# Two-layer transformer: stick-breaking then biased softmax attention, dense FFN, MoE

A Trainium2 kernel in Tile, and a series of changes to it. Each change is traced through the code, then its result is given.

Weights stream from HBM over the sync queue into `raw` tiles, which ScalarE and VectorE split into high and low F32R halves in `stream`, and `mm3` and `turned` multiply the halves on TensorE into eight fixed PSUM banks. Layer 0 runs `stick` attention and a dense FFN; layer 1 runs `soft` attention with a relative-position bias and then eight experts with the top two chosen per token. The bias is computed once as `rb` times `oh`, negated into `rv`, stored in the DRAM tile `rv_d`, and read back per head pair by `bias_tile`; `soft` adds it to negated scores, takes the minimum and exponentiates, so `BIG` marks a masked key. Semaphores follow from the tiles that each instruction reads and writes, and `behind` adds issue-order edges only.

## The inputs

The reference program's inputs, by name, type and shape:

~~~text
x: float32 [1, 256, 1024]
w_qkv: float32 [2, 1024, 3072]
w_o: float32 [2, 1024, 1024]
mixer_norm: float32 [2, 1024]
ffn_norm: float32 [2, 1024]
rel_bias: float32 [32, 16]
w1: float32 [1, 1024, 2816]
w3: float32 [1, 1024, 2816]
w2: float32 [1, 2816, 1024]
router: float32 [1, 1024, 8]
e_w1: float32 [1, 8, 1024, 3584]
e_w3: float32 [1, 8, 1024, 3584]
e_w2: float32 [1, 8, 3584, 1024]
final_norm: float32 [1024]
~~~

## The kernel

This version passes the check below. Parts that the changes do not touch are left out, as marked.

~~~python
import collections
import math
from contextlib import ExitStack
import concourse.bass as bass
import concourse.tile as tile
from concourse import mybir
from concourse.bass import ds
from concourse._compat import with_exitstack
F32 = mybir.dt.float32
F32R = mybir.dt.float32r
BF16 = mybir.dt.bfloat16
AF = mybir.ActivationFunctionType
ALU = mybir.AluOpType
PSUM = bass.MemoryType.PSUM
P = 128
D = 1024
S = 256
NB = S // P
NC = D // P
NH = 16
DH = 64
DFF = 2816
NE = 8
DFE = 3584
FC = 512
EPS = 1e-6
BIG = 1e30
N_BUCKETS = 32
MAX_DISTANCE = 128
RING = 9
RING1, RING2, RING3 = 1, 4, 3
GRAN = 2048
HALF = GRAN // 2
NV = 384
WARM = 6
WARMS = 1, 1, 1
MIDDLE = 6
PUMPS = (7, 7), (7, 7), (7, 7), (7, 7), (2, 3), (2, 3), (1, 3), (2, 2), (2, 2)
@with_exitstack
def block_kernel(ctx: ExitStack, tc: tile.TileContext, x, w_qkv, w_o, mixer_norm, ffn_norm,
                 rel_bias, w1, w3, w2, router, e_w1, e_w3, e_w2, final_norm, onehot, out):
    nc = tc.nc
    nc.scalar.preload_act_table_set("natural_log_exp_and_others")
    const = ctx.enter_context(tc.tile_pool(name="const", bufs=1))
    ring = ctx.enter_context(tc.tile_pool(name="ring", bufs=RING))
    split = ctx.enter_context(tc.tile_pool(name="split", bufs=4))
    act = ctx.enter_context(tc.tile_pool(name="act", bufs=1))
    small = ctx.enter_context(tc.tile_pool(name="small", bufs=2))
    psp = ctx.enter_context(tc.tile_pool(name="psp", bufs=1, space=PSUM))
    dramp = ctx.enter_context(tc.tile_pool(name="dramp", bufs=1, space=bass.MemoryType.DRAM))
    bank = [psp.tile([P, FC], F32, name=f"bank{i}") for i in range(8)]
    jobs = []
    def cols(w, f0, fn, nk=4):
        v = w.rearrange("(c p) f -> p c f", p=P)
        for c in range(0, NC, nk):
            jobs.append((v[:, c:c + nk, f0:f0 + fn], nk, fn))
    def rows(w, f0, fn):
        v = w[f0:f0 + fn].rearrange("(p j) d -> p j d", p=P)
        for j in range(0, fn // P, 2):
            jobs.append((v[:, j:j + 2], 2, D))
    def orows(w, r0, n=FC):
        v = w[r0:r0 + n].rearrange("(c p) d -> p c d", p=P)
        for j in range(0, n // P, 2):
            jobs.append((v[:, j:j + 2], 2, D))
    fcs = [(0, DFF % FC)] + [(f, FC) for f in range(DFF % FC, DFF, FC)]
    ecs = [(f, min(FC, DFE - f)) for f in range(0, DFE, FC)]
    for layer in range(2):
        for g in range(2):
            for part in range(3):
                cols(w_qkv[layer], part * D + g * FC, FC, 2 if (layer, g, part) == (0, 0, 0) else 4)
        for g in range(2):
            orows(w_o[layer], g * 512)
        if layer == 0:
            for i, (f0, fn) in enumerate(fcs):
                cols(w1[0], f0, fn, 4 if fn == FC else 8)
# ... lines 76 to 91 left out
    def behind(*pairs):
        for a, b in pairs:
            if b is not None:
                tc.add_manual_dep(a.ins, b.ins.name,
                                  mybir.DependencyInfo(mybir.DependencyClass.NoSync,
                                                       mybir.DependencyReason.DATA),
                                  reason="issue order")
# ... lines 99 to 101 left out
    def more_ring(name, n, side=None):
        pool = tc.tile_pool(name=name, bufs=n, side=side, reuse_waits="tile")
        slots_of.extendleft([ctx.enter_context(pool)] * n)
        load_ahead()
    def load_next():
        src, nk, fn = jobs[n_loaded[0]]
        pool = slots_of.popleft()
        slots_of.append(pool)
        t = pool.tile([P, GRAN], F32, name="raw")
        nc.sync.dma_start(t[:, :nk * fn].rearrange("p (c f) -> p c f", f=fn), src)
        loaded.append(t)
        n_loaded[0] += 1
    def load_ahead():
        while n_loaded[0] < min(n_used[0] + len(slots_of), len(jobs)):
            load_next()
    def stream(n, g=None, hold=(None, None), free=2):
        got = taken = 0
        while got < n:
# ... lines 120 to 124 left out
            for c0 in range(0, nk, k):
                wh = split.tile([P, HALF], F32R, name="wh")
                wl = split.tile([P, HALF], F32R, name="wl")
                m = k * fn
                src = t[:, c0 * fn:c0 * fn + m]
                if g is None:
                    i0 = nc.scalar.activation(wh[:, :m], src, AF.Copy)
                    i1 = nc.vector.tensor_sub(wl[:, :m], src, wh[:, :m].bitcast(F32))
                    if taken >= free:
                        behind((i0, hold[0]), (i1, hold[1]))
                else:
                    for c in range(k):
                        cs = slice(c * fn, (c + 1) * fn)
                        gc = gcol[:, g, got + c0 + c:got + c0 + c + 1]
                        i0 = nc.scalar.activation(wh[:, cs], src[:, cs], AF.Copy, scale=gc)
                        i1 = nc.vector.scalar_tensor_tensor(
                            wl[:, cs], src[:, cs], gc, wh[:, cs].bitcast(F32), op0=ALU.mult,
                            op1=ALU.subtract)
                        if taken >= free:
# ... lines 144 to 150 left out
    def mm3(ps, s, m, start, stop):
        i0 = nc.tensor.matmul(ps, s[0], m[0], start=start, stop=False)
        nc.tensor.matmul(ps, s[0], m[1], start=False, stop=False)
        i1 = nc.tensor.matmul(ps, s[1], m[0], start=False, stop=stop)
        return i0, i1
    def split_out(src, h, l):
        return (nc.scalar.activation(h, src, AF.Copy),
                nc.vector.tensor_sub(l, src, h.bitcast(F32)))
    ht = [act.tile([P, D], F32, name=f"h{b}") for b in range(NB)]
    op = ctx.enter_context(tc.tile_pool(name="op", bufs=1))
    oh_t, ol_t = (op.tile([P, NC, S], F32R, name=n, bufs=1) for n in ("oh_t", "ol_t"))
    xpool = ExitStack()
    xp = xpool.enter_context(tc.tile_pool(name="xp", bufs=1, side="right"))
    layer0 = ExitStack()
    op0 = layer0.enter_context(tc.tile_pool(name="op0", bufs=2))
    grow = op0.tile([4 * NC, P], F32, name="grow", bufs=1)
    nc.scalar.dma_start(grow[:2 * NC], mixer_norm.rearrange("l (c p) -> (l c) p", p=P))
    nc.scalar.dma_start(grow[2 * NC:], ffn_norm.rearrange("l (c p) -> (l c) p", p=P))
    for b in range(NB):
        for hs in (slice(0, FC), slice(FC, D)):
            nc.sync.dma_start(ht[b][:, hs], x[0, b * P:(b + 1) * P, hs])
        load_next()
    ones = const.tile([P, P], BF16, name="ones")
    nc.vector.memset(ones, 1.0)
    def warm(n, ps, after=None):
        i0 = after
        for _ in range(n):
            i0 = nc.tensor.matmul(ps, ones, ones.unsqueeze(1).to_broadcast([P, 4, P]),
                                  start=True, stop=True)
            behind((i0, after))
        return i0
    warm(WARM, bank[6])
    ident = const.tile([P, P], F32, name="ident")
    nc.gpsimd.memset(ident, 0.0)
    nc.gpsimd.affine_select(out=ident, in_=ident, compare_op=ALU.not_equal, fill=1.0, base=0,
                            pattern=[[-1, P]], channel_multiplier=1)
    warm(4, bank[6], nc.tensor.transpose(bank[7][:, :4 * NC], grow, ident[:4 * NC, :4 * NC]))
    gcol = const.tile([P, 4, NC], F32, name="gcol")
    nc.vector.tensor_copy(gcol.rearrange("p n c -> p (n c)"), bank[7][:, :4 * NC])
    mhalf = const.tile([P, 1], F32, name="mhalf")
    nc.gpsimd.memset(mhalf, -0.5)
    stri = const.tile([P, P], BF16, name="stri")
    nc.gpsimd.memset(stri, 1.0)
    nc.gpsimd.affine_select(out=stri, in_=stri, compare_op=ALU.is_gt, fill=0.0, base=0,
                            pattern=[[1, P]], channel_multiplier=-1)
    iota = const.tile([P, P], BF16, name="iota")
    nc.gpsimd.iota(iota, pattern=[[1, P]], base=1, channel_multiplier=0,
                   allow_small_or_imprecise_dtypes=True)
    before = const.tile([P, NE, NE], BF16, name="before")
    nc.gpsimd.memset(before, 1.0)
    nc.gpsimd.affine_select(out=before, in_=before, compare_op=ALU.is_gt, fill=0.0, base=0,
                            pattern=[[1, NE], [-1, NE]], channel_multiplier=0)
    rv_d = dramp.tile([NH, P, NV], F32, name="rv_d")
    rb = op0.tile([N_BUCKETS, NH], F32, name="rb", bufs=1)
    nc.gpsimd.dma_start(rb, rel_bias)
    oh = op0.tile([N_BUCKETS, S], F32, name="oh", bufs=1)
    nc.gpsimd.dma_start(oh, onehot)
    rv = op0.tile([NH, NV], F32, name="rv", bufs=1)
    nc.gpsimd.memset(rv[:, S:], BIG)
    def bias_rows():
        nc.tensor.matmul(bank[7][:NH, :S], rb, oh, start=True, stop=True)
        nc.vector.tensor_scalar(rv[:, :S], bank[7][:NH, :S], -1.0, None, op0=ALU.mult)
    def bias_tile(pool, h0, n):
        t = pool.tile([P, n, S], F32, name="bias")
        src = bass.AP(tensor=rv_d.tensor, offset=rv_d.offset + h0 * P * NV + P - 1,
                      ap=[[NV - 1, P], [P * NV, n], [1, S]])
        nc.gpsimd.dma_start(t, src)
        return t
    hn = [act.tile([P, D], F32, name=f"hn{b}") for b in range(NB)]
    x_h = xp.tile([P, NB, NC, P], F32R, name="x_h")
    x_l = xp.tile([P, NB, NC, P], F32R, name="x_l")
    xh, xl = ([t[:, b] for b in range(NB)] for t in (x_h, x_l))
    rms = [[const.tile([P, 1], F32, name=f"rms{n}{b}") for b in range(NB)] for n in range(4)]
    def rnorm(b, n):
        ss = small.tile([P, 1], F32, name="ss")
        tmp = sp[1][:, :D] if n == 3 else hn[b]
        i0 = nc.scalar.activation(tmp, ht[b], AF.Square, accum_out=ss)
        ms = small.tile([P, 1], F32, name="ms")
        nc.vector.tensor_scalar(ms, ss, 1.0 / D, EPS, op0=ALU.mult, op1=ALU.add)
        nc.gpsimd.tensor_tensor(rms[n][b], ms, mhalf, op=ALU.pow)
        return i0
    turned_last = [None]
    def turn(b, i):
        ps = bank[3 + 2 * b + i]
        for c in range(4):
            turned_last[0] = nc.tensor.transpose(ps[:, c * P:(c + 1) * P],
                                ht[b][:, (4 * i + c) * P:(4 * i + c + 1) * P], ident)
        return ps
    def norm_t(b, n, rms_too=True):
        for i in range(2):
            i0, i1 = split_out(turn(b, i),
                               xh[b][:, 4 * i:4 * i + 4].rearrange("p c t -> p (c t)"),
                               xl[b][:, 4 * i:4 * i + 4].rearrange("p c t -> p (c t)"))
        if rms_too:
            behind((rnorm(b, n), i0))
        return i0, i1
    def xs(b, c):
        return xh[b][:, c], xl[b][:, c]
    def rms_row(pool, n, ps):
        for b in range(NB):
            nc.tensor.matmul(ps[:, b * P:(b + 1) * P], rms[n][b].to_broadcast([P, P]), ident,
                             start=b == 0, stop=b == NB - 1, skip_group_check=True)
        t = pool.tile([P, S], F32, name="rms_row", bufs=1)
        nc.scalar.activation(t, ps[:, :S], AF.Copy)
        return t
    def turned(ps, c, w):
        for m in range(4):
            to = ps[m // 2].rearrange("p (m b t) -> p m b t", b=NB, t=P)[:, m % 2]
            ms = slice(m * P, (m + 1) * P)
            for i, (a, z) in enumerate(((0, x_h), (0, x_l), (1, x_h))):
                nc.tensor.matmul(to, w[a][:, ms], z[:, :, c], start=c + i + m % 2 == 0,
                                 stop=c == NC - 1 and m % 2 == 1 and i == 2,
                                 skip_group_check=True)
            if m % 2:
                yield
    def attention(layer, hold, bias, early, late, mid, then):
        first, pools = ExitStack(), ExitStack()
        gp = first.enter_context(tc.tile_pool(name=f"gp{layer}", bufs=1, side="right"))
        wp = pools.enter_context(tc.tile_pool(name=f"wp{layer}", bufs=2))
# ... lines 270 to 273 left out
        if not layer:
            identb = wp.tile([P, P], BF16, name="identb", bufs=1)
            nc.vector.tensor_copy(identb, ident)
            maskb = wp.tile([P, P], BF16, name="maskb", bufs=1)
            nc.gpsimd.memset(maskb, 0.0)
            nc.gpsimd.affine_select(out=maskb, in_=maskb, compare_op=ALU.is_gt, fill=-BIG, base=0,
                                    pattern=[[1, P]], channel_multiplier=-1)
            tri = wp.tile([P, P], F32, name="tri", bufs=1)
            nc.gpsimd.memset(tri, -1.0)
            nc.gpsimd.affine_select(out=tri, in_=tri, compare_op=ALU.is_ge, fill=0.0, base=0,
                                    pattern=[[-1, P]], channel_multiplier=1)
            ntri = wp.tile([P, P], F32R, name="ntri", bufs=1)
            nc.vector.tensor_copy(ntri, tri)
            nones = wp.tile([P, P], F32R, name="nones", bufs=1)
            nc.vector.tensor_scalar(nones, ones, -1.0, None, op0=ALU.mult)
        def project(g, part, banks=(0, 1)):
            if part == 2:
                t = (wp if g else gp).tile([P, NB, FC], F32, name="v", bufs=1)
                vv[g] = t
            else:
                t = (wp if g else gp).tile([P, 4, S], F32, name="qT" if part == 0 else "kT", bufs=1)
                (qT, kT)[part][g] = t
            ps = [bank[i] for i in banks]
            if part < 2 and (g, part) != (0, 0):
                for c, w in enumerate(stream(NC, layer)):
                    yield from turned(ps, c, w)
                for i in range(2):
                    nc.vector.scalar_tensor_tensor(
                        t[:, 2 * i:2 * i + 2], ps[i].rearrange("p (m t) -> p m t", t=S),
                        qs if part == 0 else 1.0,
                        row.unsqueeze(1).to_broadcast([P, 2, S]), op0=ALU.mult, op1=ALU.mult)
                return
            if (g, part) == (0, 0):
# ... lines 307 to 318 left out
            if part == 2:
                nc.scalar.activation(t[:, 0], ps[0], AF.Copy, scale=rs[0])
                nc.vector.tensor_scalar(t[:, 1], ps[1], rs[1], None, op0=ALU.mult)
                return
            nat = [wp.tile([P, FC], F32, name="nat") for _ in range(NB)]
            nc.scalar.activation(nat[0], ps[0], AF.Copy, scale=rs[0])
            nc.vector.tensor_scalar(nat[1], ps[1], rs[1], None, op0=ALU.mult)
            for b in range(NB):
                for i in range(4):
                    nc.tensor.transpose(bank[2][:, i * P:(i + 1) * P],
                                        nat[b][:, i * P:(i + 1) * P], ident)
                nc.vector.tensor_scalar(t[:, :, b * P:(b + 1) * P],
                                        bank[2].rearrange("p (i t) -> p i t", t=P), qs, None,
                                        op0=ALU.mult)
        rot = [0]
        def next_bank(p=0):
            rot[0] += 1
            if layer:
                return bank[(3, 4, 5)[rot[0] % 3]]
            if p < 6:
                return bank[(3, 4, 5, 7)[(rot[0] - 1) % 4]]
            return bank[(3, 4, 5, 3)[(rot[0] - 1) % 4]]
        halves = (0, DH)
        def values(p, ws):
            g, pr = divmod(p, 4)
            ops = bank[6]
            for kb in range(2):
                for o, wT in zip(halves, ws):
                    j0 = pr * P + o
                    nc.tensor.matmul(ops[o:o + DH, kb * P:S], vv[g][:, kb, j0:j0 + DH],
                                     wT[:, kb * S:kb * P + S], start=kb == 0, stop=kb == 1)
            split_out(ops[:, :S], oh_t[:, p], ol_t[:, p])
        def stick(p):
# ... lines 352 to 365 left out
            parts = []
            for z in zs:
                t = wp.tile([P, 3 * P], F32, name="t", bufs=3)
                nc.scalar.activation(t, z, AF.Abs)
                nc.scalar.activation(t, t, AF.Exp, scale=-1.0)
                nc.scalar.activation(t, t, AF.Ln, bias=1.0)
                nc.vector.scalar_tensor_tensor(t, z, 0.0, t, op0=ALU.max, op1=ALU.add)
                sh = wp.tile([P, 3 * P], F32R, name="sh", bufs=3)
                sl = wp.tile([P, 3 * P], F32R, name="sl", bufs=3)
                nc.vector.tensor_copy(sh, t)
                nc.vector.tensor_sub(sl, t, sh.bitcast(F32))
                parts.append((sl, sh))
            yield
            ws = []
            for z, part in zip(zs, parts):
                for i, s in enumerate(part):
                    nc.tensor.matmul(z, ntri, s, start=False, stop=False, skip_group_check=True)
                    nc.tensor.matmul(z[:, P:S], nones, s[:, S:], start=False, stop=i == 1,
                                     skip_group_check=True)
                wT = wp.tile([P, 3 * P], F32, name="wT", bufs=3)
                nc.scalar.activation(wT, z, AF.Exp)
                ws.append(wT)
            yield
            values(p, ws)
        def soft(p):
            g, pr = divmod(p, 4)
            zs = [next_bank()[:, :3 * P] for _ in halves]
            qk = [(qT[g][o:o + DH, pr], kT[g][o:o + DH, pr]) for o in halves]
            bt = bias(wp, p)
            for z, (q, k) in zip(zs, qk):
                nc.tensor.matmul(z[:, :P], q[:, :P], k[:, :P], start=True, stop=False,
                                 skip_group_check=True)
            for z, (q, k) in zip(zs, qk):
                nc.tensor.matmul(z[:, P:], q[:, P:], k, start=False, stop=True,
                                 skip_group_check=True)
            spans = ((slice(0, P), slice(P, S)), (slice(P, 3 * P), slice(0, S)))
            ss = []
            for m, z in enumerate(zs):
                s = wp.tile([P, 3 * P], F32, name="t", bufs=4)
                mn = small.tile([P, 2], F32, name="mn", bufs=4)
                sm = small.tile([P, 2], F32, name="sm", bufs=4)
                rs = small.tile([P, 2], F32, name="rsm", bufs=4)
                for b, (cs, js) in enumerate(spans):
                    nc.vector.tensor_tensor_reduce(
                        out=s[:, cs], in0=z[:, cs], in1=bt[:, m, js], scale=1.0, scalar=3e38,
                        op0=ALU.add, op1=ALU.min, accum_out=mn[:, b:b + 1])
                    nc.scalar.activation(s[:, cs], s[:, cs], AF.Exp, bias=mn[:, b:b + 1],
                                         scale=-1.0, accum_out=sm[:, b:b + 1])
                nc.vector.reciprocal(rs, sm)
                for b, (cs, js) in enumerate(spans):
                    nc.vector.tensor_scalar(s[:, cs], s[:, cs], rs[:, b:b + 1], None, op0=ALU.mult)
                ss.append(s)
            yield
            ws = []
            for s in ss:
                pt = next_bank()[:, :3 * P]
                for i in range(3):
                    nc.tensor.transpose(pt[:, i * P:(i + 1) * P], s[:, i * P:(i + 1) * P], ident)
                wT = wp.tile([P, 3 * P], F32, name="wT", bufs=3)
                nc.scalar.activation(wT, pt, AF.Copy)
                ws.append(wT)
            yield
            values(p, ws)
        def w_out(g):
            def part(b, i, w):
                pr = g * 4 + i
                first = None
                for half in range(2):
                    i0, i1 = mm3(acc[b][half],
                        (oh_t[:, pr, b * P:(b + 1) * P], ol_t[:, pr, b * P:(b + 1) * P]),
                        tuple(a[:, half * FC:(half + 1) * FC] for a in w), pr == 0, pr == NC - 1)
                    first = first or i0
                return first, i1
            if g == 0:
                for i, w in enumerate(stream(4)):
                    for b in range(NB):
                        part(b, i, w)
                        yield
                return
            ws = stream(4)
            for i in range(2):
                w = next(ws)
                for b in range(NB):
                    part(b, i, w)
                    yield
            ws = list(ws)
            for b in range(NB):
                for i in range(2):
                    first, final = part(b, i + 2, ws[i])
# ... lines 455 to 461 left out
        def chain(*gens):
            for x in gens:
                yield from x()
# ... lines 465 to 474 left out
        def pump(f, n):
            for _ in range(n):
                next(f, None)
        head = soft if layer else stick
        running = {}
        np = NH // 2
        for s in range(np + 1):
            f = fill0 if s < 6 else fill1 if s < np else fill2
# ... lines 483 to 504 left out
    def gate_mul(t, p1, p3, n, rs=None):
        if rs is None:
            nc.scalar.activation(t[:, :n], p1[:, :n], AF.Silu)
            nc.vector.tensor_mul(t[:, :n], t[:, :n], p3[:, :n])
        else:
            nc.scalar.activation(t[:, :n], p1[:, :n], AF.Silu, scale=rs)
            nc.vector.scalar_tensor_tensor(t[:, :n], p3[:, :n], rs, t[:, :n], op0=ALU.mult,
                                           op1=ALU.mult)
        return t
    def hid_t(t, n, ps, a, c, apart=True):
        k = n // P
        tv = t[:, :n].rearrange("p (f j) -> p j f" if apart else "p (j f) -> p j f", j=k)
        for j in range(k):
            nc.tensor.transpose(ps[:, j * P:(j + 1) * P], tv[:, j], ident)
        split_out(ps[:, :n], a[:, :n], c[:, :n])
        return [(a[:, j * P:(j + 1) * P], c[:, j * P:(j + 1) * P]) for j in range(k)]
    def down(ps, hT, j, w, start, stop):
        for half in range(2):
            mm3(ps[half], hT[j], tuple(a[:, half * FC:(half + 1) * FC] for a in w),
                start and j == 0, stop and j == len(hT) - 1)
    def dense_ffn(pool, hold, then):
        y = [[bank[0], bank[1]], [bank[2], bank[7]]]
        pend = None
        last = len(fcs) - 1
        for i, (f0, n) in enumerate(fcs):
            if i == 0:
                for k in range(2):
                    ws = list(stream(NC, 2, hold[0]) if k == 0 else stream(NC, 2, hold[1], 0))
                    for b in range(NB):
                        for c, w in enumerate(ws):
                            mm3(bank[3 + k + 2 * b][:, :n], xs(b, c), w, c == 0, c == NC - 1)
                row = rms_row(pool, 2, bank[7])
                hid = [gate_mul(pool.tile([P, FC], F32, name="hid"), bank[3 + 2 * b],
                                bank[4 + 2 * b], n, rms[2][b]) for b in range(NB)]
                hT = [hid_t(hid[b], n, y[b][0], pool.tile([P, FC], F32R, name="hth"),
                            pool.tile([P, FC], F32R, name="htl"), False) for b in range(NB)]
            else:
                for k in range(2):
                    for c, w in enumerate(stream(NC, 2)):
                        for _ in turned((bank[3 + 2 * k], bank[4 + 2 * k]), c, w):
                            pass
                rows2 = row.unsqueeze(1).to_broadcast([P, 2, S])
                hT = [[], []]
                for m in range(2):
                    u = [pool.tile([P, FC], F32, name="hid") for _ in range(2)]
                    for k in range(2):
                        nc.vector.tensor_mul(u[k].rearrange("p (m t) -> p m t", t=S),
                                             bank[3 + 2 * k + m].rearrange("p (m t) -> p m t", t=S),
                                             rows2)
                    nc.scalar.activation(u[0], u[0], AF.Silu)
                    nc.vector.tensor_mul(u[1], u[1], u[0])
                    a, z = (pool.tile([P, FC], F32R, name=name) for name in ("hth", "htl"))
                    split_out(u[1], a, z)
                    for j in range(2):
                        for b in range(NB):
                            ts = slice(j * S + b * P, j * S + (b + 1) * P)
                            hT[b].append((a[:, ts], z[:, ts]))
            if pend is not None:
                for j, w in enumerate(stream(len(pend[0]))):
                    for b in range(NB):
                        down(y[b], pend[b], j, w, i == 1, False)
            pend = hT
        ws = list(stream(len(pend[0])))
        for b in range(NB):
            for j, w in enumerate(ws):
                down(y[b], pend[b], j, w, False, True)
            for half in range(2):
                hs = slice(half * FC, (half + 1) * FC)
                nc.vector.tensor_add(ht[b][:, hs], ht[b][:, hs], y[b][half])
            then(b)
    hold = [norm_t(b, 0, False) for b in range(NB)]
    sp = [t.rearrange("p c t -> p (c t)") for t in (oh_t, ol_t)]
    attention(0, hold, None, bias_rows, lambda: None, lambda: None,
              lambda b: hold.append(norm_t(b, 2)))
    hold = hold[2:]
    nc.gpsimd.dma_start(rv_d, rv.unsqueeze(1).to_broadcast([NH, P, NV]))
    layer0.close()
    with tc.tile_pool(name="fp", bufs=4) as fp:
        dense_ffn(fp, hold, lambda b: hold.append(norm_t(b, 1)))
    mp = ctx.enter_context(tc.tile_pool(name="mp", bufs=1))
    rt = mp.tile([P, NC, NE], F32, name="rt")
    nc.gpsimd.dma_start(rt, router[0].rearrange("(c p) e -> p c e", p=P))
    nc.vector.tensor_mul(rt, rt, gcol[:, 3].unsqueeze(2).to_broadcast([P, NC, NE]))
    lg = mp.tile([P, NB, NE], F32, name="lg")
    rank = mp.tile([P, NB, NE], F32, name="rank")
    sel = mp.tile([P, NB, NE], BF16, name="sel")
    slot = mp.tile([P, NB, NE], F32, name="slot")
    raws = [None, None, None]
    def logits(b, after, between=None):
        lps = bank[0][:, b * NE:(b + 1) * NE]
        for c in range(NC):
            if c == MIDDLE and between:
                i0 = between()
                behind((i0, after))
                after = i0
            i0 = nc.tensor.matmul(lps, hn[b][:, c * P:(c + 1) * P], rt[:, c], start=c == 0,
                                  stop=c == NC - 1)
            behind((i0, after))
            after = i0
        return i0, nc.vector.tensor_copy(lg[:, b], lps)
    def ranks(b):
        oth = lg[:, b].unsqueeze(1).to_broadcast([P, NE, NE])
        own = lg[:, b].unsqueeze(2).to_broadcast([P, NE, NE])
        gt = mp.tile([P, NE, NE], BF16, name="gt")
        eq = mp.tile([P, NE, NE], BF16, name="eq")
        nc.vector.tensor_tensor(eq, oth, own, op=ALU.is_equal)
        nc.vector.tensor_mul(eq, eq, before)
        nc.vector.tensor_tensor(gt, oth, own, op=ALU.is_gt)
        nc.vector.tensor_add(gt, gt, eq)
        nc.vector.tensor_reduce(rank[:, b], gt, axis=mybir.AxisListType.X, op=ALU.add)
        return nc.vector.tensor_scalar(sel[:, b], rank[:, b], 2.0, None, op0=ALU.is_lt)
    def numbers(b):
        pps = bank[5 + b][:, :NE]
        if b:
            nc.tensor.matmul(pps, ones, sel[:, 0], start=True, stop=False)
        i0 = nc.tensor.matmul(pps, stri, sel[:, b], start=b == 0, stop=True)
        nc.vector.scalar_tensor_tensor(slot[:, b], pps, 1.0, sel[:, b], op0=ALU.add,
                                       op1=ALU.mult)
        return i0
    def normed(b, half, dve):
        hs = slice(half * FC, (half + 1) * FC)
        if dve:
            return nc.vector.scalar_tensor_tensor(hn[b][:, hs], ht[b][:, hs], rms[3][b],
                                                  gains[half], op0=ALU.mult, op1=ALU.mult)
        i0 = nc.scalar.activation(hn[b][:, hs], ht[b][:, hs], AF.Copy, scale=rms[3][b])
        nc.gpsimd.tensor_mul(hn[b][:, hs], hn[b][:, hs], gains[half])
        return i0
    def route(b):
# ... lines 633 to 660 left out
    def load_gains():
        xpool.close()
        more_ring("ring3", RING3, "right")
        rows = gain_pool.enter_context(tc.tile_pool(name="gains", bufs=2, side="right"))
        for half in range(2):
            t = rows.tile([P, FC], F32, name="gain")
            src = ffn_norm[1, half * FC:(half + 1) * FC]
            nc.gpsimd.dma_start(t, src.partition_broadcast(P))
            gains.append(t)
    def bias(pool, p):
        return bias_tile(pool, 2 * p, 2)
    more_ring("ring1", RING1)
    attention(1, hold[2:], bias, lambda: None, load_gains, lambda: more_ring("ring2", RING2), route)
    gain_pool.close()
    ep = ctx.enter_context(tc.tile_pool(name="ep", bufs=1, side="right"))
    eh, el = (sp[0][:, i * D:(i + 1) * D].rearrange("p (c t) -> p c t", t=P) for i in range(2))
    hts = [sp[1][:, i * FC:(i + 1) * FC] for i in range(2)]
    ys = [ep.tile([P, FC], F32R, name="yh"), sp[1][:, D + 2 * S:]]
    pe, pt = (sp[1][:, D + i * S:D + (i + 1) * S].rearrange("p (b t) -> p b t", t=P)
              for i in range(2))
    top = mp.tile([P, 2, NB, NE], F32, name="top")
    tv = mp.tile([P, 2, NB], F32, name="tv")
    isk = mp.tile([P, 2, NB, NE], F32, name="isk")
    ex = mp.tile([P, 3, NB], F32, name="ex")
    gate = mp.tile([P, NB, NE], F32, name="gate")
    def gates():
        for i in range(2):
            behind((nc.vector.tensor_scalar(isk[:, i], rank, float(i), None, op0=ALU.is_equal),
                    held[1]))
            for b in range(NB):
                nc.vector.scalar_tensor_tensor(top[:, i, b], lg[:, b], rms[3][b], isk[:, i, b],
                                               op0=ALU.mult, op1=ALU.mult)
            nc.vector.tensor_reduce(tv[:, i], top[:, i], axis=mybir.AxisListType.X, op=ALU.add)
        nc.vector.tensor_sub(ex[:, 0], tv[:, 1], tv[:, 0])
# ... lines 695 to 698 left out
        for b in range(NB):
            nc.vector.tensor_scalar(gate[:, b], isk[:, 0, b], ex[:, 1, b:b + 1], None,
                                    op0=ALU.mult)
            nc.vector.scalar_tensor_tensor(gate[:, b], isk[:, 1, b], ex[:, 2, b:b + 1],
                                           gate[:, b], op0=ALU.mult, op1=ALU.add)
    def gather(e, banks, later):
        def mark(b):
            return nc.vector.tensor_scalar(pe[:, b], iota, slot[:, b, e:e + 1], None,
                                           op0=ALU.is_equal)
        def part(b, i, later):
            ps = bank[banks[i]]
            for c in range(4):
                cc = 4 * i + c
                i0 = nc.tensor.matmul(ps[:, c * P:(c + 1) * P], hn[b][:, cc * P:(cc + 1) * P],
                                      pe[:, b].bitcast(F32), start=b == 0 and c == 0,
                                      stop=b == NB - 1 and c == 3, skip_group_check=True)
                behind((i0, later))
        def done(i):
            split_out(bank[banks[i]], eh[:, 4 * i:4 * i + 4].rearrange("p c t -> p (c t)"),
                      el[:, 4 * i:4 * i + 4].rearrange("p c t -> p (c t)"))
# ... lines 719 to 733 left out
    def slots(e):
        ps = bank[2]
        gs = small.tile([P, 1], F32, name="gs")
        for b in range(NB):
            nc.tensor.transpose(ps[:, b * P:(b + 1) * P], pe[:, b].bitcast(F32), ident)
        for b in range(NB):
            nc.tensor.matmul(ps[:, S:S + 1], pe[:, b].bitcast(F32), gate[:, b, e:e + 1],
                             start=b == 0, stop=b == NB - 1, skip_group_check=True)
        nc.scalar.activation(pt.rearrange("p b t -> p (b t)"), ps[:, :S], AF.Copy)
        nc.scalar.activation(gs, ps[:, S:S + 1], AF.Copy)
        return gs
    y = [bank[0], bank[1]]
    def split_y(half, gs, out):
        yh, yl = out
        nc.scalar.activation(yh, y[half], AF.Copy, scale=gs)
        nc.vector.scalar_tensor_tensor(yl, y[half], gs, yh.bitcast(F32), op0=ALU.mult,
                                       op1=ALU.subtract)
        return yh, yl
    def scatter(gs, halves=(0, 1), out=ys):
        n = 0
        for half in halves:
            hs = slice(half * FC, (half + 1) * FC)
            yh, yl = split_y(half, gs, out)
            for b in range(NB):
                ps = bank[7] if n % 2 else bank[2]
                n += 1
                nc.tensor.matmul(ps, pt[:, b], yl, start=True, stop=False)
                i0 = nc.tensor.matmul(ps, pt[:, b], yh, start=False, stop=True)
                i1 = nc.vector.tensor_add(ht[b][:, hs], ht[b][:, hs], ps)
        return i0, i1
# ... lines 764 to 767 left out
    pos2 = mp.tile([P, NB, NE], F32, name="pos2")
    for e in range(NE):
        for i, (f0, n) in enumerate(ecs):
# ... lines 771 to 781 left out
            t = gate_mul(ep.tile([P, FC], F32, name="nat"), bank[b1], bank[b3], n)
# ... lines 783 to 786 left out
            if i == 0:
                if done is not None:
                    scatter(done)
                else:
# ... lines 791 to 795 left out
                    most = mp.tile([P, 1], F32, name="most")
                    nc.vector.tensor_reduce(most, cps[:, :NE], axis=mybir.AxisListType.X,
                                            op=ALU.max)
                    most_i = mp.tile([P, 1], mybir.dt.int32, name="most_i")
# ... lines 800 to 803 left out
    row = ep.tile([P, FC], F32, name="nat")
    one = sp[0][:, D:D + P]
    nc.gpsimd.tensor_scalar(one, ident, 0.0, 1.0, op0=ALU.mult, op1=ALU.add)
    one = one.bitcast(F32)
    for half in range(2):
        nc.sync.dma_start(row[32 * half:32 * half + 1],
                          final_norm[half * FC:(half + 1) * FC].unsqueeze(0))
    most_v = nc.values_load(most_i[0:1, 0:1], min_val=0, max_val=S)
    def rest(e):
        gs = small.tile([P, 1], F32, name="gs")
        scr = ring.tile([P, GRAN], F32, name="raw")
        scr2 = ring.tile([P, GRAN], F32, name="raw")
# ... lines 816 to 823 left out
        ge = small.tile([P, NB], F32, name="ge")
# ... lines 825 to 839 left out
        for i, (f0, n) in enumerate(ecs):
            for w, ps in ((e_w1, bank[3]), (e_w3, bank[4])):
                wv = w[0][ds(e, 1)].rearrange("o (c p) f -> p (o c) f", p=P)
                for c in range(0, NC, 4):
                    t = ring.tile([P, GRAN], F32, name="raw")
# ... lines 845 to 856 left out
            for j in range(0, 4, 2):
                t = ring.tile([P, GRAN], F32, name="raw")
# ... lines 859 to 867 left out
        for half in range(2):
            hs = slice(half * FC, (half + 1) * FC)
            nc.vector.tensor_scalar(yf[:, hs], bank[5 + half], gs, None, op0=ALU.mult)
            for b in range(NB):
                nc.tensor.matmul(bank[3 + b], pt[:, b], yf[:, hs], start=True, stop=True)
# ... lines 873 to 876 left out
    ss = small.tile([P, NB, 2], F32, name="ss2")
# ... lines 878 to 887 left out
    for b in range(NB):
        behind((nc.vector.tensor_mul(ht[b][:, :FC], ht[b][:, :FC], bank[3]), i1))
        ms = small.tile([P, 1], F32, name="ms")
        nc.vector.tensor_scalar(ms, ss[:, b, 0:1], 1.0 / D, EPS, op0=ALU.mult, op1=ALU.add)
        i1 = nc.vector.scalar_tensor_tensor(ms, ss[:, b, 1:2], 1.0 / D, ms, op0=ALU.mult,
                                            op1=ALU.add)
        rs = small.tile([P, 1], F32, name="rs")
        nc.gpsimd.tensor_tensor(rs, ms, mhalf, op=ALU.pow)
        nc.scalar.activation(hn[b][:, :FC], ht[b][:, :FC], AF.Copy, scale=rs)
        nc.sync.dma_start(out[0, b * P:(b + 1) * P, :FC], hn[b][:, :FC])
        nc.vector.scalar_tensor_tensor(hn[b][:, FC:], ht[b][:, FC:], rs, bank[4],
                                       op0=ALU.mult, op1=ALU.mult)
        nc.sync.dma_start(out[0, b * P:(b + 1) * P, FC:], hn[b][:, FC:])
_INS = ['x', 'w_qkv', 'w_o', 'mixer_norm', 'ffn_norm', 'rel_bias', 'w1', 'w3', 'w2', 'router',
        'e_w1', 'e_w3', 'e_w2', 'final_norm']
_OUTS = [((1, S, D), 'float32')]
def _bucket_onehot():
    import numpy as np
    dist = np.arange(S - 1, -1, -1)
    exact = N_BUCKETS // 2
    nf = np.maximum(dist, 1).astype(np.float32)
    large = exact + (np.log(nf / np.float32(exact)) / np.float32(math.log(MAX_DISTANCE / exact))
                     * np.float32(N_BUCKETS - exact)).astype(np.int32)
    bucket = np.where(dist < exact, dist, np.minimum(large, N_BUCKETS - 1))
    return (np.arange(N_BUCKETS)[:, None] == bucket[None, :]).astype(np.float32)
def kernel(**inputs):
# ... lines 914 to 921 left out
    for name, a in given:
        arrays[f"in_{name}_dram"] = a
        args.append(nc.dram_tensor(f"in_{name}_dram", a.shape, _mybir.dt.from_np(a.dtype), kind="ExternalInput").ap())
    for i, (shape, dtype) in enumerate(_OUTS):
        dt = _mybir.dt.from_np(_np.dtype(dtype))
        args.append(nc.dram_tensor(f"out_{i}_dram", shape, dt, kind="ExternalOutput").ap())
# ... lines 928 to 933 left out
~~~

## The check

Each version is built for the chip and then run in the instruction-level simulator with its race detector on. The run must end, and the outputs must be finite and agree with the reference within bounds. A version can fail by a data race (a PSUM bank conflict among them), a semaphore race, a deadlock, NaN or inf, wrong values, a read of memory that it has not written, or a refusal by the build. The simulator fills memory that was never written with NaN and refuses most reads of bytes that still belong to an earlier tile. Tile gives a tile its slot at its first write; tiles of one tag take their slots in the order in which the code first writes them, while other ready work may be reordered; a deadlock over slots is found when the kernel is built.

## Change 1, to the kernel above

~~~diff
--- before.py
+++ after.py
@@ -206,14 +206,14 @@
     oh = op0.tile([N_BUCKETS, S], F32, name="oh", bufs=1)
     nc.gpsimd.dma_start(oh, onehot)
     rv = op0.tile([NH, NV], F32, name="rv", bufs=1)
-    nc.gpsimd.memset(rv[:, S:], BIG)
+    nc.gpsimd.memset(rv, BIG)
     def bias_rows():
         nc.tensor.matmul(bank[7][:NH, :S], rb, oh, start=True, stop=True)
-        nc.vector.tensor_scalar(rv[:, :S], bank[7][:NH, :S], -1.0, None, op0=ALU.mult)
+        nc.vector.tensor_scalar(rv[:, P - 1:P - 1 + S], bank[7][:NH, :S][:, ::-1], -1.0, None, op0=ALU.mult)
     def bias_tile(pool, h0, n):
         t = pool.tile([P, n, S], F32, name="bias")
-        src = bass.AP(tensor=rv_d.tensor, offset=rv_d.offset + h0 * P * NV + P - 1,
-                      ap=[[NV - 1, P], [P * NV, n], [1, S]])
+        src = bass.AP(tensor=rv_d.tensor, offset=rv_d.offset + h0 * NV,
+                      ap=[[1, P], [NV, n], [1, S]])
         nc.gpsimd.dma_start(t, src)
         return t
     hn = [act.tile([P, D], F32, name=f"hn{b}") for b in range(NB)]
~~~

The change fills all of `rv` with `BIG`, writes the negated bias reversed from column `P - 1`, and makes `bias_tile` read `rv_d` with partition step 1 and head step `NV`. Two things are to be checked: whether offset `h0 * NV` and step `NV` reach each head's row in `rv_d`, and whether `bt[:, m, js]` in `soft` gives every key its own distance.

`nc.gpsimd.dma_start(rv_d, rv.unsqueeze(1).to_broadcast([NH, P, NV]))` still fills `rv_d` as `[NH, P, NV]`, so head h begins at element h * 128 * 384 = h * 49152. The new `bias_tile` starts at `h0 * NV` and steps `NV` per head, which puts head h at h * 384. For h up to 15 that is copy number h of head 0's row. Every element read is written, but all sixteen heads get head 0's bias.

Column i of `onehot` stands for distance 255 - i, so the reversed write puts distance d at column 127 + d of `rv`, with `BIG` in columns 0 to 126. `bt[p, m, j]` is column p + j, hence distance p + j - 127.

`soft` uses j = 128 + k for the first query block. That gives distance p + k + 1 where p - k is needed, and the column is never below 128, so no future key is masked. In the second block j = k gives p + k - 127 where 128 + p - k is needed. Both faults give wrong attention weights without any illegal access.

Verdict: it gives wrong values.

Result: the version gave wrong values.

~~~text
output 0 (1, 256, 1024): relative error 1.878e-01 (under 2e-2 is asked for); farthest at (0, 0, 560): 0.8087981343269348 for -1.7711586952209473
~~~

## Change 2, to the kernel above

~~~diff
--- before.py
+++ after.py
@@ -200,20 +200,20 @@
     nc.gpsimd.memset(before, 1.0)
     nc.gpsimd.affine_select(out=before, in_=before, compare_op=ALU.is_gt, fill=0.0, base=0,
                             pattern=[[1, NE], [-1, NE]], channel_multiplier=0)
-    rv_d = dramp.tile([NH, P, NV], F32, name="rv_d")
+    rv_d = dramp.tile([NH, NV], F32, name="rv_d")
     rb = op0.tile([N_BUCKETS, NH], F32, name="rb", bufs=1)
     nc.gpsimd.dma_start(rb, rel_bias)
     oh = op0.tile([N_BUCKETS, S], F32, name="oh", bufs=1)
     nc.gpsimd.dma_start(oh, onehot)
     rv = op0.tile([NH, NV], F32, name="rv", bufs=1)
-    nc.gpsimd.memset(rv[:, S:], BIG)
+    nc.gpsimd.memset(rv, BIG)
     def bias_rows():
         nc.tensor.matmul(bank[7][:NH, :S], rb, oh, start=True, stop=True)
-        nc.vector.tensor_scalar(rv[:, :S], bank[7][:NH, :S], -1.0, None, op0=ALU.mult)
+        nc.vector.tensor_scalar(rv[:, P - 1:P - 1 + S], bank[7][:NH, :S][:, ::-1], -1.0, None, op0=ALU.mult)
     def bias_tile(pool, h0, n):
         t = pool.tile([P, n, S], F32, name="bias")
-        src = bass.AP(tensor=rv_d.tensor, offset=rv_d.offset + h0 * P * NV + P - 1,
-                      ap=[[NV - 1, P], [P * NV, n], [1, S]])
+        src = bass.AP(tensor=rv_d.tensor, offset=rv_d.offset + h0 * NV,
+                      ap=[[1, P], [NV, n], [1, S]])
         nc.gpsimd.dma_start(t, src)
         return t
     hn = [act.tile([P, D], F32, name=f"hn{b}") for b in range(NB)]
@@ -577,7 +577,7 @@
     attention(0, hold, None, bias_rows, lambda: None, lambda: None,
               lambda b: hold.append(norm_t(b, 2)))
     hold = hold[2:]
-    nc.gpsimd.dma_start(rv_d, rv.unsqueeze(1).to_broadcast([NH, P, NV]))
+    nc.gpsimd.dma_start(rv_d, rv)
     layer0.close()
     with tc.tile_pool(name="fp", bufs=4) as fp:
         dense_ffn(fp, hold, lambda b: hold.append(norm_t(b, 1)))
~~~

The change shrinks `rv_d` to one row per head, stores the negated bias reversed from column `P - 1` of `rv`, and makes `bias_tile` read overlapping windows of that row. Two things are to be checked: whether every window `bias_tile` reads stays inside its head's row of `rv_d`, and whether the key order of `bt` matches the columns of `z` that `soft` adds it to.

`rv_d` is now `[NH, NV]`, and `nc.gpsimd.dma_start(rv_d, rv)` writes all 384 columns of each head, since the memset covers all of `rv`. `bias_tile` reads element (h0 + m) * 384 + p + j, with p up to 127 and j up to 255. The largest column is 382, so each window stays inside its head's row, and the head step matches the new shape.

Column i of `onehot` stands for distance 255 - i; the reversed write therefore puts distance d at column 127 + d, with `BIG` in columns 0 to 126. `bt[p, m, j]` holds distance p + j - 127, which grows with j. The distance from a fixed query must shrink as the key index grows.

For query p of the first block, `js` starts at 128, so key k gets column 128 + p + k: distance p + k + 1, and never `BIG`. Query 0 thus weighs keys 0 to 127 although only key 0 is allowed. For query 128 the columns are k, so keys 0 to 126 are masked and the future keys 129 to 255 are kept. The softmax is wrong in every head.

Verdict: it gives wrong values.

Result: the version gave wrong values.

~~~text
output 0 (1, 256, 1024): relative error 1.941e-01 (under 2e-2 is asked for); farthest at (0, 0, 560): 0.8844470977783203 for -1.771158218383789
~~~

## Change 3, to the kernel above

~~~diff
--- before.py
+++ after.py
@@ -407,7 +407,7 @@
                 rs = small.tile([P, 2], F32, name="rsm", bufs=4)
                 for b, (cs, js) in enumerate(spans):
                     nc.vector.tensor_tensor_reduce(
-                        out=s[:, cs], in0=z[:, cs], in1=bt[:, m, js], scale=1.0, scalar=3e38,
+                        out=s[:, cs], in0=z[:, cs], in1=bt[:, m, ::-1][:, js], scale=1.0, scalar=3e38,
                         op0=ALU.add, op1=ALU.min, accum_out=mn[:, b:b + 1])
                     nc.scalar.activation(s[:, cs], s[:, cs], AF.Exp, bias=mn[:, b:b + 1],
                                          scale=-1.0, accum_out=sm[:, b:b + 1])
~~~

The change makes `soft` read the bias tile `bt` with its last dimension reversed before the slice `js` is taken. Two things are to be checked: whether `bt[:, m, ::-1][:, js]` selects, for both spans, the elements that belong to the keys in `z[:, cs]`, and whether the order in which `bias_rows` and `bias_tile` lay out distances is the one a reversed read needs.

`spans` pairs `z[:, :P]` with `slice(P, S)` and `z[:, P:]` with `slice(0, S)`. Reversal comes first, so position u of the reversed view is element 255 - u of `bt`. Key k of the first query block has u = 128 + k and reads element 127 - k; key k of the second block has u = k and reads element 255 - k. The shapes match, so nothing is refused.

`bias_rows` writes column i of `rv` with the negated bias of distance 255 - i, and columns 256 to 383 hold `BIG`. In `bias_tile` the partition step `NV - 1` and start `P - 1` make element j of partition p column 127 - p + j, which is distance 128 + p - j. That distance already falls as j grows.

With the reversal, the first block reads column 254 - p - k: distance p + k + 1 where p - k is needed, and never a `BIG` column, so the causal mask is gone. The second block reads column 382 - p - k: `BIG` lands on keys with p + k below 127, which are past keys, while future keys pass. The attention weights are wrong.

Verdict: it gives wrong values.

Result: the version gave wrong values.

~~~text
output 0 (1, 256, 1024): relative error 1.941e-01 (under 2e-2 is asked for); farthest at (0, 0, 560): 0.8844470977783203 for -1.7711586952209473
~~~

## Change 4, to the kernel above

~~~diff
--- before.py
+++ after.py
@@ -200,20 +200,20 @@
     nc.gpsimd.memset(before, 1.0)
     nc.gpsimd.affine_select(out=before, in_=before, compare_op=ALU.is_gt, fill=0.0, base=0,
                             pattern=[[1, NE], [-1, NE]], channel_multiplier=0)
-    rv_d = dramp.tile([NH, P, NV], F32, name="rv_d")
+    rv_d = dramp.tile([NH, NV], F32, name="rv_d")
     rb = op0.tile([N_BUCKETS, NH], F32, name="rb", bufs=1)
     nc.gpsimd.dma_start(rb, rel_bias)
     oh = op0.tile([N_BUCKETS, S], F32, name="oh", bufs=1)
     nc.gpsimd.dma_start(oh, onehot)
     rv = op0.tile([NH, NV], F32, name="rv", bufs=1)
-    nc.gpsimd.memset(rv[:, S:], BIG)
+    nc.gpsimd.memset(rv, BIG)
     def bias_rows():
         nc.tensor.matmul(bank[7][:NH, :S], rb, oh, start=True, stop=True)
-        nc.vector.tensor_scalar(rv[:, :S], bank[7][:NH, :S], -1.0, None, op0=ALU.mult)
+        nc.vector.tensor_scalar(rv[:, P - 1:P - 1 + S], bank[7][:NH, :S][:, ::-1], -1.0, None, op0=ALU.mult)
     def bias_tile(pool, h0, n):
         t = pool.tile([P, n, S], F32, name="bias")
-        src = bass.AP(tensor=rv_d.tensor, offset=rv_d.offset + h0 * P * NV + P - 1,
-                      ap=[[NV - 1, P], [P * NV, n], [1, S]])
+        src = bass.AP(tensor=rv_d.tensor, offset=rv_d.offset + h0 * NV,
+                      ap=[[1, P], [NV, n], [1, S]])
         nc.gpsimd.dma_start(t, src)
         return t
     hn = [act.tile([P, D], F32, name=f"hn{b}") for b in range(NB)]
@@ -407,7 +407,7 @@
                 rs = small.tile([P, 2], F32, name="rsm", bufs=4)
                 for b, (cs, js) in enumerate(spans):
                     nc.vector.tensor_tensor_reduce(
-                        out=s[:, cs], in0=z[:, cs], in1=bt[:, m, js], scale=1.0, scalar=3e38,
+                        out=s[:, cs], in0=z[:, cs], in1=bt[:, m, ::-1][:, js], scale=1.0, scalar=3e38,
                         op0=ALU.add, op1=ALU.min, accum_out=mn[:, b:b + 1])
                     nc.scalar.activation(s[:, cs], s[:, cs], AF.Exp, bias=mn[:, b:b + 1],
                                          scale=-1.0, accum_out=sm[:, b:b + 1])
@@ -577,7 +577,7 @@
     attention(0, hold, None, bias_rows, lambda: None, lambda: None,
               lambda b: hold.append(norm_t(b, 2)))
     hold = hold[2:]
-    nc.gpsimd.dma_start(rv_d, rv.unsqueeze(1).to_broadcast([NH, P, NV]))
+    nc.gpsimd.dma_start(rv_d, rv)
     layer0.close()
     with tc.tile_pool(name="fp", bufs=4) as fp:
         dense_ffn(fp, hold, lambda b: hold.append(norm_t(b, 1)))
~~~

The change keeps one row per head in `rv_d`, stores the negated bias reversed in `rv`, reads overlapping windows of it in `bias_tile`, and reverses `bt` in `soft`. Two things are to be checked: whether the two reversals and the window step give query and key their distance, with `BIG` at masked keys, and whether every element `bias_tile` reads is written and inside its head's row.

`onehot` column i stands for distance 255 - i, and `bias_rows` reads the bank with `[:, ::-1]`, so column 127 + d of `rv` holds the negated bias of distance d for d from 0 to 255. Columns 0 to 126 keep `BIG`. `bias_tile` gives `bt[p, m, j]` column p + j, and the reversed view at position u gives column p + 255 - u.

In the second query block u = k, so the column is 255 + p - k: distance 128 + p - k, the distance from query 128 + p. In the first block u = 128 + k, so the column is 127 + p - k: distance p - k. In both, a future key falls below column 127 and meets `BIG`.

The memset writes all 384 columns before `bias_rows` overwrites 127 to 382, and `nc.gpsimd.dma_start(rv_d, rv)` copies whole rows. The largest column read is 127 + 255 = 382, and head step `NV` is the row length of `[NH, NV]`. The windows overlap only as a source, and the Trainium skill's page "DMA: Bandwidth & Descriptors" allows a source to repeat.

Verdict: it passes the check.

Result: the version passed the check.

## Change 5, on top of change 4

~~~diff
--- before.py
+++ after.py
@@ -28,7 +28,7 @@
 N_BUCKETS = 32
 MAX_DISTANCE = 128
 RING = 9
-RING1, RING2, RING3 = 1, 4, 3
+RING1, RING2, RING3 = 1, 3, 3
 GRAN = 2048
 HALF = GRAN // 2
 NV = 384
~~~

The change lowers `RING2` from 4 to 3, so the pool `ring2` and the rotation `slots_of` each have one slot fewer. Two things are to be checked: whether the remaining slots cover the most `raw` tiles that `stream` and its callers hold at once, and whether every load that `load_ahead` issues takes a slot whose earlier tile is released without waiting on that load.

`more_ring("ring2", RING2)` passes one number that sets both `bufs=n` and the count of entries that `slots_of.extendleft` adds. With 3, the pool has three buffers and the rotation names it three times; the four pools hold 9 + 1 + 3 + 3 = 16 buffers. The printed reads of a raw tile in `stream` are the splits into `wh` and `wl` through `src = t[:, c0 * fn:c0 * fn + m]`, and `turned` and `mm3` take pairs of halves. A list such as `ws = list(stream(len(pend[0])))` therefore holds `split` slots and no raw slot.

`load_next` moves each pool from the front of `slots_of` to the back, so a fourth `ring2` load comes `len(slots_of)` loads after the first. `load_ahead` stops at `n_used[0] + len(slots_of)`, so that load is issued only when the first tile's job is already counted as used.

Jobs are consumed in order, and the old tile is released by its own splits, which need no later load. No circle of slots forms. The direct `ring.tile` calls in `rest` draw on `ring`, whose 9 buffers are unchanged.

Verdict: it passes the check.

Result: the version passed the check.

## Change 6, on top of change 4

~~~diff
--- before.py
+++ after.py
@@ -206,10 +206,10 @@
     oh = op0.tile([N_BUCKETS, S], F32, name="oh", bufs=1)
     nc.gpsimd.dma_start(oh, onehot)
     rv = op0.tile([NH, NV], F32, name="rv", bufs=1)
-    nc.gpsimd.memset(rv, BIG)
+    nc.gpsimd.memset(rv[:, :P], BIG)
     def bias_rows():
         nc.tensor.matmul(bank[7][:NH, :S], rb, oh, start=True, stop=True)
-        nc.vector.tensor_scalar(rv[:, P - 1:P - 1 + S], bank[7][:NH, :S][:, ::-1], -1.0, None, op0=ALU.mult)
+        nc.vector.tensor_scalar(rv[:, P - 1:P - 1 + S], bank[7][:NH, :S], -1.0, None, op0=ALU.mult)
     def bias_tile(pool, h0, n):
         t = pool.tile([P, n, S], F32, name="bias")
         src = bass.AP(tensor=rv_d.tensor, offset=rv_d.offset + h0 * NV,
~~~

The change limits the `BIG` memset to the first `P` columns of `rv` and has `bias_rows` write the negated bias from column `P - 1` without reversal. Two things are to be checked: whether every column of `rv` that the DMA into `rv_d` reads has been written, and whether column `P - 1 + i` of `rv` holds the distance that `bias_tile` and the reversed read in `soft` expect.

`rv` is `[NH, NV]` with `NV = 384`. The memset now writes columns 0 to 127, and `bias_rows` writes `rv[:, P - 1:P - 1 + S]`, columns 127 to 382. No other printed line writes `rv`, so column 383 of all sixteen rows is never written. `nc.gpsimd.dma_start(rv_d, rv)` reads the full tile, all 384 columns, and so reads that column. The simulator refuses this read of `rv`. On a chip this alone would do no harm, because `bias_tile` reads at most column 127 + 255 = 382 of a row.

Column i of the bank stands for distance 255 - i, so without the reversal column 127 + i holds distance 255 - i. For query 128 + p and key k, `bias_tile` and the reversed read in `soft` pick column 255 + p - k, which now holds distance 127 - p + k where 128 + p - k is needed. That is a second fault, in the values. It would act only in layer 1's `soft`, whereas the DMA out of `rv` stands right after `attention(0, ...)`, so the unwritten column is met first.

Verdict: it reads memory that it has not written, or goes out of bounds.

Result: the version read memory that it had not written, or went out of bounds.

~~~text
RuntimeError: Attempt to read data for sbuf tensor rv_143 (id: 22) accessed memory that's partially uninitialized
~~~
